# A change to a kernel

A Trainium2 kernel in Tile. Each change is traced through the code before it is run; then its result is given, and at the end why.

## The inputs

From the reference program:

~~~python
D_MODEL = 1024
BATCH = 1
SEQ = 1024
DEPTH = 1
D_MIX = D_MODEL
RET_WIDTH = D_MIX // 2
RET_HEADS = 4
RET_HEAD_DIM = RET_WIDTH // RET_HEADS
RET_CHUNK = 128
ROPE_BASE = 10000.0
SSM_WIDTH = D_MIX - RET_WIDTH
SSM_GROUP = 16
SSM_GROUPS = SSM_WIDTH // SSM_GROUP
SSM_STATE = 64
DT_MIN = 1e-3
DT_MAX = 1e-1
D_FF = 4 * D_MODEL
NORM_EPS = 1e-6
IN_COLS = 4 * RET_WIDTH + SSM_WIDTH
kernel_name = "hymba_retnet_s5_sandwich_block"
_first_inputs = setup_inputs
~~~

The reference program's inputs, by name, type and shape:

~~~text
x: float32 [1, 1024, 1024]
norm_mix_pre: float32 [1, 1024]
norm_mix_post: float32 [1, 1024]
w_in: float32 [1, 1024, 2560]
ret_gn_gain: float32 [1, 512]
ssm_lambda_re: float32 [1, 32, 64]
ssm_lambda_im: float32 [1, 32, 64]
ssm_log_dt: float32 [1, 32]
ssm_b_re: float32 [1, 32, 64, 16]
ssm_b_im: float32 [1, 32, 64, 16]
ssm_c_re: float32 [1, 32, 16, 64]
ssm_c_im: float32 [1, 32, 16, 64]
ssm_d: float32 [1, 512]
w_glu: float32 [1, 512, 1024]
w_out: float32 [1, 1024, 1024]
norm_mlp_pre: float32 [1, 1024]
norm_mlp_post: float32 [1, 1024]
w_ff1: float32 [1, 1024, 4096]
w_ff2: float32 [1, 4096, 1024]
~~~

## The kernel

This version passes the check below.

~~~python
import math
import bisect
import re
from contextlib import ExitStack
import numpy as np
import concourse.bacc as _bacc
import concourse.bass as bass
import concourse.tile as tile
from concourse import mybir
from concourse._compat import with_exitstack
from concourse.bass_utils import run_bass_kernel_spmd
from concourse.masks import make_identity
F32 = mybir.dt.float32
F32R = mybir.dt.float32r
I32 = mybir.dt.int32
AF = mybir.ActivationFunctionType
ALU = mybir.AluOpType
MUL, ADD, SUB = ALU.mult, ALU.add, ALU.subtract
PSUM = bass.MemoryType.PSUM
DRAM = bass.MemoryType.DRAM
P = 128
D = 1024
L = 1024
KB = D // P
T = 8
NCH = L // P
H = 4
G = 32
GC = 16
FB = 32
EPS = 1e-6
BUFS = {"x": 8, "rawwu": 8, "rawwqkg": 3, "rawwva": 3, "rawwvb": 3, "rawwglu": 3, "rawwo": 3,
        "raww": 4, "msq": 4, "xr": 4}
NSMALL = 1336
MAGIC = 12582912.0
LOG_GAMMA = tuple(
    float.fromhex(v)
    for v in ("-0x1.0415d8p-5", "-0x1.98ea76p-7", "-0x1.4355dcp-8", "-0x1.004016p-9")
)
@with_exitstack
def hybrid_block_kernel(ctx, tc, x, gain, wu, wv, wqkg, wglu, wout, wff1, wff2, lam, bc, dsk,
                        rope, dmask, xi, zeta, sgn, edge, out):
    nc = tc.nc
    V, S, GP, TE = nc.vector, nc.scalar, nc.gpsimd, nc.tensor
    cp = ctx.enter_context(tc.tile_pool(name="cp", bufs=1))
    u2 = ctx.enter_context(tc.tile_pool(name="u2"))
    dr = ctx.enter_context(tc.tile_pool(name="dr", bufs=1, space=DRAM))
    pa = ctx.enter_context(tc.tile_pool(name="pa", bufs=4, space=PSUM))
    pm = ctx.enter_context(tc.tile_pool(name="pm", bufs=3, space=PSUM))
    pt = ctx.enter_context(tc.tile_pool(name="pt", bufs=1, space=PSUM))
    def half(name, dt=F32, shape=(P, 512)):
        tag = re.sub("[0-9_]+", "", name)
        return u2.tile(list(shape), dt, tag=tag, name=name, bufs=BUFS.get(tag))
    def acc_ps(name, shape=(P, 512)):
        return pa.tile(list(shape), F32, tag="acc", name=name)
    def mi_ps(name, shape=(P, 512)):
        return pm.tile(list(shape), F32, tag="mi", name=name)
    small = cp.tile([P, NSMALL], F32, tag="small", name="small")
    used = [0]
    def st_ps(name):
        return pt.tile([P, 512], F32, tag="st", name=name)
    def const(name, shape, dt=F32):
        n = int(np.prod(shape[1:]))
        n8 = -(-n // 8) * 8
        o = used[0]
        used[0] += n8
        assert used[0] <= NSMALL, used[0]
        r = small[0:shape[0], o:o + n]
        if dt != F32:
            r = r.bitcast(dt)
        if len(shape) == 3:
            r = r.rearrange("p (a b) -> p a b", b=shape[2])
        return r
    rings = {}
    def ring(tag, shape, bufs):
        if tag not in rings:
            rings[tag] = [[const(f"{tag}{i}", shape) for i in range(bufs)], 0]
        r = rings[tag]
        r[1] += 1
        return r[0][r[1] % bufs]
    clock, marks, stat, last = [0.0], [], [None], [None]
    gate_info = mybir.DependencyInfo(mybir.DependencyClass.NoSync, mybir.DependencyReason.SCHED_ONLY)
    def mm(out_, lhsT, rhs, cost, **kw):
        r = TE.matmul(out_, lhsT, rhs, **kw)
        if stat[0] is not None:
            tc.add_manual_dep(r.ins, stat[0].ins.name, gate_info, reason="in order")
            stat[0] = None
        marks.append((clock[0], r.ins))
        clock[0] += cost
        return r
    def load(dst, src, lead=None):
        r = nc.sync.dma_start(dst, src)
        if lead is not None:
            i = bisect.bisect_right(marks, clock[0] - lead, key=lambda m: m[0]) - 1
            if i >= 0:
                tc.add_manual_dep(r.ins, marks[i][1].name, gate_info, reason="load no earlier")
    def split(hi, lo, src, scale=None):
        if scale is None:
            S.activation(hi, src, AF.Copy)
            V.tensor_tensor(lo, src, hi.bitcast(F32), op=SUB)
        else:
            S.activation(hi, src, AF.Copy, scale=scale)
            V.scalar_tensor_tensor(lo, src, scale, hi.bitcast(F32), op0=MUL, op1=SUB)
    def split_new(name, src, scale=None, shape=(P, 512)):
        hi, lo = half("hi_" + name, F32R, shape), half("lo_" + name, F32R, shape)
        split(hi, lo, src, scale)
        return hi, lo
    def mm3(ps, a, b, first, last):
        (ah, al), (bh, bl) = a, b
        c = 0.216 * ps.free_size() / 512
        mm(ps, ah, bh, c, start=first, stop=False)
        mm(ps, ah, bl, c, start=False, stop=False)
        mm(ps, al, bh, c, start=False, stop=last)
    hs = [slice(0, 512), slice(512, 1024)]
    def wload(name, src, lead=22.0):
        r = []
        for i in range(2):
            raw = half(f"raw_{name}_{i}")
            load(raw, src[:, hs[i]], lead)
            r.append(split_new(f"{name}_{i}", raw))
        return r
    def wblk(w, k):
        o = (k % 4) * P
        return tuple(z[:, o:o + P] for z in w[k // 4])
    gains = const("gains", [P, 36])
    load(gains, gain)
    g_pre, g_post = gains[:, 0:8], gains[:, 8:16]
    g_mpre, g_mpost = gains[:, 16:24], gains[:, 24:32]
    ones2 = const("ones2", [P, 2])
    V.memset(ones2, 1.0)
    mhalf = const("mhalf", [P, 8])
    V.memset(mhalf, -0.5)
    ident = const("ident", [P, P])
    make_identity(nc, ident)
    hT, wus, xacc = [], [], [half("xacc0"), half("xacc1")]
    def x_half(k, hf):
        xr = half(f"x_{k}{hf}")
        load(xr, x[k][:, hs[hf]])
        r = split_new(f"h{k}{hf}", xr, g_pre[:, k:k + 1])
        if k == 0:
            S.activation(xacc[hf], xr, AF.Square)
        else:
            S.activation(xr, xr, AF.Square)
            GP.tensor_tensor(xacc[hf], xacc[hf], xr, op=ADD)
        return r
    for k in range(KB):
        h0 = x_half(k, 0)
        if k % 2 == 0:
            wus += wload(f"wu{k}", wu[k // 2])
        hT.append([h0])
    for k in range(KB):
        hT[k].append(x_half(k, 1))
    lm = const("lm", [P, 3, G])
    load(lm, lam)
    sg_ = const("sgn_t", [P, 2])
    load(sg_, sgn)
    s_pm, s_mp = sg_[:, 0:1], sg_[:, 1:2]
    ed = const("ed", [GC, GC])
    load(ed, edge)
    dk = const("dk", [GC, G])
    load(dk, dsk)
    bcs = [half(f"bc{i}", shape=(P, G, GC)) for i in range(4)]
    for i in range(4):
        load(bcs[i], bc[:, i])
    a_b, b_b, a_c, b_c = bcs
    def rstd(name, sums, n):
        t = ring("rt", (P, 4), 3)[:, 0:n]
        V.tensor_scalar(t, sums, 1.0 / D, EPS, op0=MUL, op1=ADD)
        r = ring("rr", (P, 4), 4)[:, 0:n]
        GP.tensor_tensor(r, t, mhalf[:, 0:n], op=ALU.pow)
        return r
    def in_place(gen):
        n, last[0] = len(marks), None
        next(gen, None)
        stat[0] = last[0]
        if stat[0] is not None:
            tc.add_manual_dep(stat[0].ins, marks[n - 1][1].name, gate_info, reason="in order")
    def norm_sums(name, parts, n, bank=st_ps):
        ps = bank(f"ns_{name}")
        for i, a in enumerate(parts):
            for j in range(n):
                last[0] = TE.matmul(ps[:, 2 * j:2 * j + 2], a[:, j * P:(j + 1) * P], ones2,
                                    start=(i + j == 0), stop=(i == len(parts) - 1 and j == n - 1))
        return rstd(name, ps[:, 0:2 * n].rearrange("p (j two) -> p j two", two=2)[:, :, 0], n)
    def norm_bcast(name, r, n, bank=st_ps):
        pb = bank(f"nb_{name}")
        for j in range(n):
            last[0] = TE.matmul(pb[:, j * P:(j + 1) * P], r[:, j:j + 1].to_broadcast([P, P]), ident,
                                start=True, stop=True)
        return pb[:, 0:n * P]
    ud = dr.tile([T, 512, P], F32, name="ud")
    yd = dr.tile([T, GC, G, P], F32, name="yd")
    xs = dr.tile([KB, P, L], F32, name="xs")
    R, rv = [], []
    for hf in range(2):
        n64 = slice(hf * 64, hf * 64 + 64)
        pss = [acc_ps(f"u_{hf}_{b}") for b in range(4)]
        for k in range(KB):
            for b in range(4):
                mm3(pss[b], tuple(z[:, b * P:(b + 1) * P] for z in wus[k]), hT[k][hf],
                    k == 0, k == KB - 1)
        us = [half(f"us_{hf}{b}") for b in range(4)]
        for b in range(4):
            S.activation(us[b], pss[b], AF.Copy)
        rr = norm_sums(f"x{hf}", [xacc[hf]], 4)
        rv.append(rr)
        R.append(half(f"R{hf}"))
        S.activation(R[hf], norm_bcast(f"x{hf}", rr, 4), AF.Copy)
        for b in range(4):
            uT = half(f"uT_{hf}{b}", shape=(P, T, 64))
            V.tensor_tensor(uT.rearrange("p t n -> p n t"), us[b].rearrange("p (n t) -> p n t", t=T),
                            R[hf].rearrange("p (n t) -> p n t", t=T), op=MUL)
            load(ud[:, b * P:(b + 1) * P, n64].rearrange("t c n -> c t n"), uT)
    def sm(name, shape=(P, G), dt=F32):
        return const(name, shape, dt)
    def ts(o, a, s1, op0, s2=None, op1=None):
        if op1 is None:
            V.tensor_scalar(o, a, s1, None, op0=op0)
        else:
            V.tensor_scalar(o, a, s1, s2, op0=op0, op1=op1)
    def tt(o, a, b, op):
        V.tensor_tensor(o, a, b, op=op)
    def stt(o, a, s, b, op0, op1):
        V.scalar_tensor_tensor(o, a, s, b, op0=op0, op1=op1)
    def horner(q, v, cs):
        ts(q, v, cs[0], MUL)
        for c in cs[1:]:
            stt(q, q, c, v, ADD, MUL)
    def cmul(e1, e2, o_r, o_i, ar, ai, br, bi, tr, ti):
        e1.tensor_tensor(o_r, ar, br, op=MUL)
        e1.tensor_tensor(tr, ai, bi, op=MUL)
        e1.tensor_tensor(o_r, o_r, tr, op=SUB)
        e2.tensor_tensor(o_i, ar, bi, op=MUL)
        e2.tensor_tensor(ti, ai, br, op=MUL)
        e2.tensor_tensor(o_i, o_i, ti, op=ADD)
    t0, t1, t2 = sm("t0"), sm("t1"), sm("t2")
    dt_, q = sm("dt"), sm("q")
    ts(t0, lm[:, 2], -150.0, ALU.max, 100.0, ALU.min)
    ts(t1, t0, 1.0 / math.log(2.0), MUL, MAGIC, ADD)
    ts(t1, t1, MAGIC, SUB)
    ln2_hi = 0.693359375
    stt(t0, t1, -ln2_hi, t0, MUL, ADD)
    stt(t0, t1, ln2_hi - math.log(2.0), t0, MUL, ADD)
    horner(q, t0, [1.0 / math.factorial(i) for i in range(8, 0, -1)])
    ts(t1, t1, 127.0, ADD, 0.0, ALU.max)
    ts(t1, t1, 255.0, ALU.min, 8388608.0, MUL)
    ti = sm("ti", dt=I32)
    V.tensor_copy(ti, t1)
    stt(dt_, q, 1.0, ti.bitcast(F32), ADD, MUL)
    lre, e, an = sm("lre"), sm("e"), sm("an")
    ts(lre, lm[:, 0], -1e-4, ALU.min)
    lim = lm[:, 1]
    tt(t0, lre, dt_, MUL)
    ts(t0, t0, -100.0, ALU.max, 1.0 / 256.0, MUL)
    horner(e, t0, [1.0 / math.factorial(i) for i in range(7, 0, -1)])
    for _ in range(8):
        stt(e, e, 2.0, e, ADD, MUL)
    tt(an, lim, dt_, MUL)
    ts(t1, an, 1.0 / (2.0 * math.pi), MUL, MAGIC, ADD)
    ts(t1, t1, MAGIC, SUB)
    rest = 2.0 * math.pi
    for bits in (6, 14, 22):
        part = round(rest * 2.0 ** bits) / 2.0 ** bits
        stt(an, t1, -part, an, MUL, ADD)
        rest -= part
    stt(an, t1, -rest, an, MUL, ADD)
    ts(an, an, 0.25, MUL)
    tt(t0, an, an, MUL)
    sn, cm = sm("sn"), sm("cm")
    horner(q, t0, [1.0 / 362880, -1.0 / 5040, 1.0 / 120, -1.0 / 6])
    stt(sn, q, 1.0, an, ADD, MUL)
    horner(cm, t0, [-1.0 / 3628800, 1.0 / 40320, -1.0 / 720, 1.0 / 24, -0.5])
    def double_angle():
        stt(t1, cm, 1.0, sn, ADD, MUL)
        stt(cm, sn, -2.0, sn, MUL, MUL)
        ts(sn, t1, 2.0, MUL)
    double_angle()
    double_angle()
    pw, qw, vw, t8 = (half(n, shape=(P, 2, T, G)) for n in ("pw", "qw", "vw", "t8"))
    pr, pi = pw[:, 0], pw[:, 1]
    qr, qi, vr, vi = qw[:, 0], qw[:, 1], vw[:, 0], vw[:, 1]
    lb_r, lb_i = sm("lbr"), pi[:, 0]
    stt(t0, e, 1.0, cm, ADD, MUL)
    tt(lb_r, t0, e, ADD)
    stt(lb_i, e, 1.0, sn, ADD, MUL)
    ts(pr[:, 0], lb_r, 1.0, ADD)
    kr, ki = qr[:, 0], qi[:, 0]
    tt(t0, lre, lre, MUL)
    tt(t1, lim, lim, MUL)
    tt(t0, t0, t1, ADD)
    V.reciprocal(t0, t0)
    tt(t1, lb_r, lre, MUL)
    tt(t2, lb_i, lim, MUL)
    tt(t1, t1, t2, ADD)
    tt(kr, t1, t0, MUL)
    tt(t1, lb_i, lre, MUL)
    tt(t2, lb_r, lim, MUL)
    tt(t1, t1, t2, SUB)
    tt(ki, t1, t0, MUL)
    def double_up(r, i, j, w, n):
        sh = [P, n, G]
        cmul(V, V, r[:, w:w + n], i[:, w:w + n], r[:, 0:n], i[:, 0:n],
             r[:, w - 1:w].to_broadcast(sh), i[:, w - 1:w].to_broadcast(sh),
             t8[:, 0, 0:n], t8[:, 1, 0:n])
    for w in (1, 2, 4):
        double_up(pr, pi, 1, w, w)
    sh7 = [P, T - 1, G]
    cmul(V, V, qr[:, 1:T], qi[:, 1:T], pr[:, 0:T - 1], pi[:, 0:T - 1],
         qr[:, 0:1].to_broadcast(sh7), qi[:, 0:1].to_broadcast(sh7),
         t8[:, 0, 0:T - 1], t8[:, 1, 0:T - 1])
    ts(qi, qi, s_mp, MUL)
    ts(vr, pr, s_pm, MUL)
    ts(vi, pi, -1.0, MUL)
    for _ in range(3):
        stt(e, e, 2.0, e, ADD, MUL)
        double_angle()
    rho = sm("rho")
    ts(rho, e, 1.0, ADD)
    fa_r, fa_i = half("fa_r", shape=(P, 16, G)), half("fa_i", shape=(P, 16, G))
    fb = half("fb", shape=(P, 2, T, G))
    ts(t0, cm, 1.0, ADD)
    tt(t1, t0, t0, MUL)
    tt(t2, sn, sn, MUL)
    tt(t1, t1, t2, ADD)
    ts(t1, t1, -0.5, MUL, 1.5, ADD)
    tt(fa_r[:, 0], t0, t1, MUL)
    tt(t0, sn, t1, MUL)
    ts(fa_i[:, 0], t0, s_mp, MUL)
    for w in (1, 2, 4, 8):
        double_up(fa_r, fa_i, 1, w, w)
    fbr, fbi = fb[:, 0], fb[:, 1]
    V.memset(fbr[:, 0], 1.0)
    V.memset(fbi[:, 0], 0.0)
    V.tensor_copy(fbr[:, 1], fa_r[:, 15])
    V.tensor_copy(fbi[:, 1], fa_i[:, 15])
    for w, n in ((1, 1), (2, 2), (4, 2)):
        double_up(fbr[:, 1:], fbi[:, 1:], 1, w, n)
    double_up(fbr[:, 1:], fbi[:, 1:], 1, 6, 1)
    cs = half("cs", shape=(P, G, GC))
    ts(cs, a_c, s_pm, MUL)
    de = half("de", shape=(P, G, GC))
    GP.tensor_tensor(de[0:GC], dk.unsqueeze(2).to_broadcast([GC, G, GC]),
                     ed.unsqueeze(1).to_broadcast([GC, G, GC]), op=MUL)
    s3 = (P, 4, P)
    s4 = (P, 4, T, GC)
    def ssm_part(ei):
        g0 = ei * 4
        gs = slice(g0, g0 + 4)
        UT = half(f"UT{ei}", shape=s3)
        for m in range(T):
            load(UT[m * GC:(m + 1) * GC],
                 ud[T - 1 - m, ei * 64:(ei + 1) * 64, :].rearrange("(g c) n -> c g n", c=GC))
        def outer(dst, a, lr, b, li, nm):
            tmp = half(f"tmp{nm}{ei}", shape=s4)
            def bx(m):
                return m[:, gs].unsqueeze(2).to_broadcast(list(s4))
            def by(m):
                return m[:, :, gs].rearrange("p m g -> p g m").unsqueeze(3).to_broadcast(list(s4))
            V.tensor_tensor(dst, bx(a), by(lr), op=MUL)
            GP.tensor_tensor(tmp, bx(b), by(li), op=MUL)
            V.tensor_tensor(dst, dst, tmp, op=ADD)
        W = half(f"W{ei}", shape=s4)
        outer(W, a_b, qr, b_b, qi, "w")
        kt = ring("kt", (P, 4, GC), 2)
        kps = mi_ps(f"kps{ei}", (P, 4, GC))
        for g in range(4):
            TE.matmul(kps[:, g], W[:, g], cs[:, g0 + g], start=True, stop=True)
        S.activation(kt, kps, AF.Copy)
        V.tensor_tensor(kt[0:GC], kt[0:GC], de[0:GC, gs], op=ADD)
        MR = half(f"MR{ei}", shape=(P, T, 4, GC))
        GP.memset(MR, 0.0)
        for t in range(T):
            r0 = (T - 1 - t) * GC
            load(MR[r0:P, t], kt[0:P - r0])
        WT = half(f"WT{ei}", shape=s3)
        wps = mi_ps(f"wps{ei}", s3)
        for g in range(4):
            TE.transpose(wps[:, g], W[:, g].rearrange("p m c -> p (m c)"), ident)
        S.activation(WT, wps, AF.Copy)
        VV = half(f"VV{ei}", shape=s4)
        outer(VV, a_c, vr, b_c, vi, "v")
        yield
        Fr, Fi = half(f"Fr{ei}", shape=s3), half(f"Fi{ei}", shape=s3)
        A, B = half(f"A{ei}", shape=s3), half(f"B{ei}", shape=s3)
        shf = [P, 4, T, 16]
        def lowp(m):
            return m[:, :, gs].rearrange("p a g -> p g a").unsqueeze(2).to_broadcast(shf)
        def highp(m):
            return m[:, :, gs].rearrange("p a g -> p g a").unsqueeze(3).to_broadcast(shf)
        def v4(m):
            return m.rearrange("p g (b a) -> p g b a", a=16)
        cmul(V, GP, v4(Fr), v4(Fi), lowp(fa_r), lowp(fa_i), highp(fbr), highp(fbi), v4(A), v4(B))
        xps = mi_ps(f"xps{ei}", s3)
        for g in range(4):
            TE.matmul(xps[:, g], WT[:, g], UT[:, g], start=True, stop=True)
        V.tensor_tensor(A, xps, Fr, op=MUL)
        V.tensor_tensor(B[0:64], xps[64:128], Fi[64:128], op=MUL)
        V.tensor_tensor(B[64:128], xps[0:64], Fi[0:64], op=MUL)
        GP.tensor_tensor(A, A, B, op=ADD)
        yield
        for g in range(4):
            V.tensor_tensor_scan(B[:, g], rho[:, g0 + g:g0 + g + 1].to_broadcast([P, P]),
                                 A[:, g], 0.0, op0=MUL, op1=ADD)
        n1 = P - 1
        GP.tensor_tensor(A[:, :, 0:n1], B[:, :, 0:n1], Fr[:, :, 0:n1], op=MUL)
        C = half(f"C{ei}", shape=s3)
        V.tensor_tensor(C[0:64, :, 0:n1], B[64:128, :, 0:n1], Fi[64:128, :, 0:n1], op=MUL)
        V.tensor_tensor(C[64:128, :, 0:n1], B[0:64, :, 0:n1], Fi[0:64, :, 0:n1], op=MUL)
        SS = half(f"SS{ei}", shape=s3)
        V.memset(SS[:, :, 0], 0.0)
        V.tensor_tensor(SS[:, :, 1:P], A[:, :, 0:n1], C[:, :, 0:n1], op=SUB)
        MT = half(f"MT{ei}", shape=s4)
        S.activation(MT.rearrange("p g t c -> p t g c"), MR, AF.Copy)
        yps = mi_ps(f"yps{ei}", s3)
        for g in range(4):
            TE.matmul(yps[:, g], MT[:, g], UT[:, g], start=True, stop=False)
            TE.matmul(yps[:, g], VV[:, g], SS[:, g], start=False, stop=True)
        Y = half(f"Y{ei}", shape=s3)
        S.activation(Y, yps, AF.Gelu_apprx_tanh)
        load(yd[:, :, gs, :].rearrange("t c g n -> (t c) g n"), Y)
        yield
    def ssm():
        for ei in range(8):
            yield from ssm_part(ei)
    side = ssm()
    def step(n=1):
        for _ in range(n):
            next(side, None)
    vh = [None] * H
    def v_pair(pr_):
        w = wload(f"wva{pr_}", wv[2 * pr_]) + wload(f"wvb{pr_}", wv[2 * pr_ + 1])
        for h in (2 * pr_, 2 * pr_ + 1):
            vh[h] = [half(f"v_{h}{hf}", shape=s3) for hf in range(2)]
        for c in range(NCH):
            ps = acc_ps(f"v_{pr_}{c}")[:, 0:256]
            o = (c % 4) * P
            for k in range(KB):
                f = (k % 2) * 256
                mm3(ps, tuple(z[:, o:o + P] for z in hT[k][c // 4]),
                    tuple(z[:, f:f + 256] for z in w[k // 2]), k == 0, k == KB - 1)
            for i in range(2):
                S.activation(vh[2 * pr_ + i][c // 4][:, c % 4], ps[:, i * P:(i + 1) * P], AF.Copy,
                             scale=rv[c // 4][:, c % 4:c % 4 + 1])
    tabs = []
    for i in range(2):
        pair = []
        for hf in range(2):
            t = half(f"rope{i}{hf}")
            load(t, rope[:, i, hs[hf]], 20.0)
            GP.tensor_tensor(t, t, R[hf], op=MUL)
            pair.append(t)
        tabs.append(pair)
    dm, xis = half("dm", shape=(P, H, P)), half("xis", shape=(P, H, P))
    load(dm, dmask, 10.0)
    load(xis, xi, 10.0)
    zet = const("zet", [P, H])
    load(zet, zeta)
    hgain = const("hgain", [P, H])
    V.tensor_scalar(hgain, gains[:, 32:36], 0.5, None, op0=MUL)
    def proj(name, w, hf):
        ps = acc_ps(name)
        for k in range(KB):
            mm3(ps, wblk(w, k), hT[k][hf], k == 0, k == KB - 1)
        return ps
    def head_half(h, hh, qh, kh, sgt, Rs, gam):
        nm = f"{h}{hh}"
        q_, k_, v_ = qh[hh], kh[hh], vh[h][hh]
        stp = mi_ps(f"st{nm}", s3)
        for i in range(4):
            TE.matmul(stp[:, i], k_[:, i], q_[:, i], start=True, stop=True)
        smk = half(f"sm{nm}", shape=s3)
        V.tensor_tensor(smk, stp, dm[:, h].unsqueeze(1).to_broadcast(list(s3)), op=MUL)
        ktp = mi_ps(f"ktp{nm}", s3)
        kz = half(f"kz{nm}", shape=s3)
        for i in range(4):
            TE.transpose(ktp[:, i], k_[:, i], ident)
        S.activation(kz, ktp, AF.Copy, scale=zet[:, h:h + 1])
        sps = mi_ps(f"sps{nm}", s3)
        n_s = 4 - hh
        for i in range(n_s):
            TE.matmul(sps[:, i], kz[:, i], v_[:, i], start=True, stop=True)
        for i in range(n_s):
            c = hh * 4 + i
            if c == 0:
                S.activation(Rs[0][:, 0], sps[:, 0], AF.Copy)
            else:
                V.scalar_tensor_tensor(Rs[c // 4][:, c % 4], Rs[(c - 1) // 4][:, (c - 1) % 4], gam,
                                       sps[:, i], op0=MUL, op1=ADD)
        GP.tensor_tensor(q_, q_, xis[:, h].unsqueeze(1).to_broadcast(list(s3)), op=MUL)
        yield
        yps = mi_ps(f"y{nm}", s3)
        bst, mv = ring("bst", (P, 4, 6), 3), ring("mv", (P, 4, 2), 3)
        for i in range(4):
            c = hh * 4 + i
            TE.matmul(yps[:, i], smk[:, i], v_[:, i], start=True, stop=(c == 0))
            if c > 0:
                TE.matmul(yps[:, i], q_[:, i], Rs[(c - 1) // 4][:, (c - 1) % 4], start=False, stop=True)
        for i in range(4):
            V.bn_stats(bst[:, i], yps[:, i])
            V.bn_aggr(mv[:, i], bst[:, i])
        rs, nmr = ring("rs", (P, 4), 3), ring("nmr", (P, 4), 3)
        V.tensor_scalar(rs, mv[:, :, 1], EPS, None, op0=ADD)
        GP.tensor_tensor(rs, rs, mhalf[:, 0:4], op=ALU.pow)
        V.scalar_tensor_tensor(nmr, mv[:, :, 0], -1.0, rs, op0=MUL, op1=MUL)
        yn = half(f"yn{nm}", shape=s3)
        for i in range(4):
            S.activation(yn[:, i], yps[:, i], AF.Identity, bias=nmr[:, i:i + 1], scale=rs[:, i:i + 1])
        yield
        ytp = mi_ps(f"yt{nm}")
        for i in range(4):
            TE.transpose(ytp[:, i * P:(i + 1) * P], yn[:, i], ident)
        V.tensor_tensor(sgt[hh], ytp, sgt[hh], op=MUL)
        yield
    yret = [None] * H
    queue, flight = [], []
    qkv = {}
    def tick():
        step(1)
        pstep(1)
    def gate_unit(h, w):
        sgt = []
        for hf in range(2):
            tick()
            ps = proj(f"pg{h}{hf}", w, hf)
            a, b = half(f"ga{h}{hf}"), half(f"gb{h}{hf}")
            V.tensor_tensor(a, ps, R[hf], op=MUL)
            S.activation(b, a, AF.Tanh, scale=0.5)
            V.scalar_tensor_tensor(a, b, 1.0, a, op0=ADD, op1=MUL)
            sgt.append(a)
        yret[h] = sgt
    def qk_unit(h, j, w):
        pair = []
        for hf in range(2):
            nm = f"{h}{j}{hf}"
            tick()
            ps = proj(f"pj{nm}", w, hf)
            a, b = half(f"ra{nm}", shape=s3), half(f"rb{nm}")
            af = a.rearrange("p c i -> p (c i)")
            V.tensor_tensor(af, ps, tabs[0][hf], op=MUL)
            V.tensor_tensor(b[0:64], ps[64:128], tabs[1][hf][64:128], op=MUL)
            V.tensor_tensor(b[64:128], ps[0:64], tabs[1][hf][0:64], op=MUL)
            GP.tensor_tensor(af, af, b, op=ADD)
            pair.append(a)
        qkv[h, j] = pair
    def retain(h):
        Rs = [half(f"Rs{h}{hf}", shape=s3) for hf in range(2)]
        gam = float(np.exp(np.float64(np.float32(P) * np.float32(LOG_GAMMA[h]))))
        for hh in range(2):
            queue.append(head_half(h, hh, qkv[h, 0], qkv[h, 1], yret[h], Rs, gam))
    def pstep(n=1):
        for _ in range(n):
            if queue:
                flight.append(queue.pop(0))
            for g in reversed(list(flight)):
                if next(g, "end") == "end":
                    flight.remove(g)
    units = [(gate_unit, h, 3 * h + 2) for h in range(H)]
    units += [(qk_unit, h, 3 * h + j) for h in range(H) for j in range(2)]
    wn = wload(f"wqkg{units[0][2]}", wqkg[units[0][2]])
    for i, (fn, h, wi) in enumerate(units):
        w = wn
        if i + 1 < len(units):
            wn = wload(f"wqkg{units[i + 1][2]}", wqkg[units[i + 1][2]])
        if fn is gate_unit:
            gate_unit(h, w)
        else:
            qk_unit(h, wi % 3, w)
        if i == 7:
            v_pair(0)
            retain(0)
            retain(1)
    step(100)
    v_pair(1)
    retain(2)
    retain(3)
    ysp = []
    for qd in range(4):
        pair = []
        for hf in range(2):
            t = half(f"ysT{qd}{hf}", shape=(P, T, 64))
            for g in range(8):
                load(t[g * GC:(g + 1) * GC],
                     yd[:, :, qd * 8 + g, hf * 64:hf * 64 + 64].rearrange("t c n -> c t n"))
            pair.append(split_new(f"s{qd}{hf}", t.rearrange("p t n -> p n t"), None, (P, 64, T)))
        ysp.append([tuple(z.rearrange("p n t -> p (n t)") for z in a) for a in pair])
    ymix, wos = [None] * KB, []
    for j in range(4):
        w = wload(f"wglu{j}", wglu[j])
        gl = []
        for hf in range(2):
            pstep(1)
            pab = []
            for ab in range(2):
                ps = acc_ps(f"gl{j}{hf}{ab}")
                for k in range(4):
                    mm3(ps, wblk(w, ab * 4 + k), ysp[k][hf], k == 0, k == 3)
                pab.append(ps)
            th = half(f"gth{j}{hf}")
            S.activation(th, pab[1], AF.Tanh, scale=0.5)
            V.scalar_tensor_tensor(th, th, 1.0, pab[0], op0=ADD, op1=MUL)
            gl.append(split_new(f"g{j}{hf}", th, 0.5))
        ymix[4 + j] = gl
        for b in (2 * j, 2 * j + 1):
            wos.append(wload(f"wo{b}", wout[b]))
    pstep(20)
    for b in range(H):
        ymix[b] = [split_new(f"r{b}{hf}", yret[b][hf], hgain[:, b:b + 1]) for hf in range(2)]
    h2 = [[], []]
    R2 = [half("R2_0"), half("R2_1")]
    def mix_half(hf):
        sqa, mx = None, []
        for b in range(KB):
            ps = acc_ps(f"mx{hf}{b}")
            for k in range(KB):
                mm3(ps, wblk(wos[b], k), ymix[k][hf], k == 0, k == KB - 1)
            m = half(f"mxs{hf}{b}")
            S.activation(m, ps, AF.Copy, scale=g_post[:, b:b + 1])
            mx.append(m)
            sq = half(f"msq{hf}{b}")
            S.activation(sq, ps, AF.Square)
            if sqa is None:
                sqa = sq
            elif b < KB - 1:
                GP.tensor_tensor(sqa, sqa, sq, op=ADD)
            yield
        rb = half(f"rb_m{hf}")
        S.activation(rb, norm_bcast(f"m{hf}", norm_sums(f"m{hf}", [sqa, sq], 4), 4), AF.Copy)
        acc = None
        for b in range(KB):
            xr = half(f"xr{hf}{b}")
            load(xr, x[b][:, hs[hf]], 10.0)
            m = mx[b]
            (GP if b % 4 == 3 else V).tensor_tensor(m, m, rb, op=MUL)
            V.tensor_tensor(xr, m, xr, op=ADD)
            load(xs[b][:, hs[hf]], xr)
            h2[hf].append(split_new(f"h2_{hf}{b}", xr, g_mpre[:, b:b + 1]))
            S.activation(xr, xr, AF.Square)
            if acc is None:
                acc = xr
            else:
                GP.tensor_tensor(acc, acc, xr, op=ADD)
            if b % 2 == 1:
                yield
        S.activation(R2[hf], norm_bcast(f"h{hf}", norm_sums(f"h{hf}", [acc], 4), 4), AF.Copy)
        yield
    m0, m1 = mix_half(0), mix_half(1)
    for _ in range(KB):
        next(m0)
    next(m1)
    next(m1)
    for _ in range(KB - 2):
        next(m0, None)
        next(m1)
    for _ in m0:
        pass
    for _ in m1:
        pass
    CB = 2
    NC = FB // CB
    macc = [[half(f"macc{hf}{b}") for b in range(KB)] for hf in range(2)]
    w1s, w2s, acts = {}, {}, {}
    def ff1(c, hf):
        if c not in w1s:
            w1s[c] = [wload(f"w1_{f}", wff1[f]) for f in range(c * CB, (c + 1) * CB)]
        for i in range(CB):
            for _ in range(2):
                if c + 2 >= NC and hf == 1 and ending:
                    next(ending[0][0], None)
            f = c * CB + i
            ps = mi_ps(f"f1_{f}{hf}")
            for k in range(KB):
                mm3(ps, wblk(w1s[c][i], k), h2[hf][k], k == 0, k == KB - 1)
            rl = half(f"rl{f}{hf}")
            V.scalar_tensor_tensor(rl, ps, 0.0, R2[hf], op0=ALU.max, op1=MUL)
            hi, lo = half(f"ah{f}{hf}", F32R), half(f"al{f}{hf}", F32R)
            S.activation(hi, rl, AF.Square)
            GP.tensor_tensor(rl, rl, rl, op=MUL)
            V.tensor_tensor(lo, rl, hi.bitcast(F32), op=SUB)
            acts[(f, hf)] = (hi, lo)
    ending = []
    def pump(b):
        if ending and b in ending[0][1]:
            in_place(ending[0][0])
    def ff2(c, hf, parts=((0, 512),), n=1):
        for cc in range(c, c + n):
            if cc not in w2s:
                w2s[cc] = [wload(f"w2_{f}", wff2[f]) for f in range(cc * CB, (cc + 1) * CB)]
        for a0, a1 in parts:
            sl = slice(a0, a1)
            for b in range(KB):
                pump(b)
                ps = acc_ps(f"f2_{c}{hf}{b}_{a0}")[:, 0:a1 - a0]
                for i in range(n * CB):
                    mm3(ps, wblk(w2s[c + i // CB][i % CB], b),
                        tuple(z[:, sl] for z in acts[(c * CB + i, hf)]), i == 0, i == n * CB - 1)
                m = macc[hf][b][:, sl]
                if c == 0:
                    S.activation(m, ps, AF.Copy)
                else:
                    V.tensor_tensor(m, m, ps, op=ADD)
            if c + n == NC:
                while ending:
                    if next(ending[0][0], "end") == "end":
                        ending.pop(0)
                at = (0, 2, 4, 5, 6, 7) if hf == 0 else (0, 1, 2, 3, 4, 5)
                ending.append((final(hf, sl), at))
    def final(hf, sl):
        w = sl.stop - sl.start
        n = w // P
        last = hf == 1 and sl.stop == 512
        o = slice(hf * 512 + sl.start, hf * 512 + sl.stop)
        nb = 512 // w
        acc, sqs, xrs = None, [], []
        for b in range(0, KB, nb):
            xr = half(f"x1_{hf}{b}_{sl.start}", shape=(P, nb, w))
            load(xr, xs[b:b + nb, :, o].rearrange("b p c -> p b c"), 15.0)
            xrs.append(xr)
        for b in range(KB):
            sq = half(f"fsq{hf}{b}_{sl.start}")[:, 0:w]
            S.activation(sq, macc[hf][b][:, sl], AF.Square)
            if 0 < b < KB - (2 if last else 1):
                (V if hf == 1 else GP).tensor_tensor(sqs[0], sqs[0], sq, op=ADD)
            else:
                sqs.append(sq)
        yield
        nm = f"f{hf}_{sl.start}"
        r = norm_sums(nm, sqs, n, mi_ps)
        yield
        pb = norm_bcast(nm, r, n, mi_ps)
        rb = half(f"rb_{nm}")[:, 0:w]
        S.activation(rb, pb, AF.Copy)
        yield
        for b in range(KB):
            m = macc[hf][b][:, sl]
            g = g_mpost[:, b:b + 1]
            xr = xrs[b // nb][:, b % nb]
            if b in (1, 3, 5):
                S.activation(m, m, AF.Copy, scale=g)
                GP.tensor_tensor(m, m, rb, op=MUL)
                GP.tensor_tensor(xr, xr, m, op=ADD)
            else:
                V.scalar_tensor_tensor(m, m, g, pb, op0=MUL, op1=MUL)
                V.tensor_tensor(xr, xr, m, op=ADD)
            if b % nb == nb - 1:
                b0 = b - nb + 1
                q = nc.scalar if last and b % 4 == 3 else nc.sync
                q.dma_start(out[b0:b + 1, :, o].rearrange("b p c -> p b c"), xrs[b // nb])
            if b % 2 == 1:
                yield
    for item in ((ff1, 0, 0), (ff1, 1, 0), (ff2, 0, 0), (ff1, 0, 1), (ff1, 1, 1), (ff2, 0, 1)):
        item[0](*item[1:])
    for c in range(1, NC - 3):
        ff1(c + 1, 0)
        ff1(c + 1, 1)
        ff2(c, 0)
        ff2(c, 1)
    w, y, z = NC - 3, NC - 2, NC - 1
    for item in ((ff1, y, 0), (ff2, w, 0), (ff1, z, 0), (ff2, w, 1), (ff2, y, 0, ((0, 512),), 2),
                 (ff1, y, 1), (ff1, z, 1), (ff2, y, 1, ((0, 256), (256, 512)), 2)):
        item[0](*item[1:])
    for _ in ending[0][0]:
        pass
def _constants():
    j = np.arange(L)
    pos = j.astype(np.float32)
    inv = (10000.0 ** (-np.arange(64) / 64.0)).astype(np.float32)
    ang = (pos[None, :] * inv[:, None]).astype(np.float32).astype(np.float64)
    cos, sin = np.cos(ang), np.sin(ang)
    rope = np.stack([np.concatenate([cos, cos]), np.concatenate([sin, -sin])], axis=1)
    i = np.arange(P)
    loc = i.astype(np.float64)
    lg = np.array(LOG_GAMMA, np.float64)
    scale = 128.0 ** -0.5
    diff = loc[None, :] - loc[:, None]
    dmask = np.where(diff[:, None, :] >= 0,
                     np.exp(np.maximum(diff, 0.0)[:, None, :] * lg[None, :, None]), 0.0) * scale
    xi = np.broadcast_to(np.exp((loc + 1.0)[None, None, :] * lg[None, :, None]), (P, H, P))
    zeta = np.exp((P - 1 - loc)[:, None] * lg[None, :]) * scale
    sgn = np.ones((P, 2))
    sgn[64:, 0] = -1.0
    sgn[:64, 1] = -1.0
    return [np.ascontiguousarray(a, dtype=np.float32)
            for a in (rope, dmask, xi, zeta, sgn, np.eye(GC))]
def _arrays(x, norm_mix_pre, norm_mix_post, w_in, ret_gn_gain, ssm_lambda_re, ssm_lambda_im,
            ssm_log_dt, ssm_b_re, ssm_b_im, ssm_c_re, ssm_c_im, ssm_d, w_glu, w_out,
            norm_mlp_pre, norm_mlp_post, w_ff1, w_ff2):
    def cont(a):
        return np.ascontiguousarray(a)
    def col_blocks(w):
        r, c = w.shape
        return cont(w.reshape(r // P, P, c // P, P).transpose(2, 1, 0, 3).reshape(c // P, P, r))
    def row_pairs(w):
        return cont(w.reshape(4, 2, P, 512).transpose(0, 2, 1, 3).reshape(4, P, 1024))
    def row_quads(w):
        q = w.reshape(2, 4, P, 2, 256).transpose(3, 0, 2, 1, 4)
        return cont(q.reshape(4, P, 1024))
    def per_block(g):
        return g.reshape(-1, P).T
    xT = cont(np.asarray(x)[0].T.reshape(KB, P, L))
    gain = cont(np.concatenate([per_block(np.asarray(g)[0]) for g in (
        norm_mix_pre, norm_mix_post, norm_mlp_pre, norm_mlp_post, ret_gn_gain)], axis=1))
    w = np.asarray(w_in)[0]
    wu, wv = row_pairs(w[:, 2048:]), row_quads(w[:, 1024:1536])
    qkg = np.stack([col_blocks(w[:, o:o + 512]) for o in (0, 512, 1536)], axis=1)
    wqkg = cont(qkg.reshape(12, P, 1024))
    wg = np.asarray(w_glu)[0].reshape(4, P, 2, 4, P)
    wglu = cont(wg.transpose(3, 1, 2, 0, 4).reshape(4, P, 1024))
    wout = col_blocks(np.asarray(w_out)[0])
    wff1 = col_blocks(np.asarray(w_ff1)[0])
    wff2 = cont(np.asarray(w_ff2)[0].reshape(FB, P, D))
    def dup(a):
        return np.concatenate([a, a], axis=0)
    re, im = np.asarray(ssm_lambda_re)[0].T, np.asarray(ssm_lambda_im)[0].T
    ldt = np.broadcast_to(np.asarray(ssm_log_dt)[0][None, :], (64, G))
    lam = cont(np.stack([dup(re), dup(im), dup(ldt)], axis=1))
    br, bi = (np.asarray(b)[0].transpose(1, 0, 2) for b in (ssm_b_re, ssm_b_im))
    cr, ci = (np.asarray(c)[0].transpose(2, 0, 1) for c in (ssm_c_re, ssm_c_im))
    bc = cont(np.stack([np.concatenate(p, axis=0) for p in
                        ((br, bi), (bi, br), (cr, ci), (ci, cr))], axis=1))
    dsk = cont(np.asarray(ssm_d)[0].reshape(G, GC).T)
    return [xT, gain, wu, wv, wqkg, wglu, wout, wff1, wff2, lam, bc, dsk] + _constants()
NAMES = ("x", "gain", "wu", "wv", "wqkg", "wglu", "wout", "wff1", "wff2", "lam", "bc", "dsk",
         "rope", "dmask", "xi", "zeta", "sgn", "edge")
def kernel(x, norm_mix_pre, norm_mix_post, w_in, ret_gn_gain, ssm_lambda_re, ssm_lambda_im,
           ssm_log_dt, ssm_b_re, ssm_b_im, ssm_c_re, ssm_c_im, ssm_d, w_glu, w_out,
           norm_mlp_pre, norm_mlp_post, w_ff1, w_ff2):
    arrays = _arrays(x, norm_mix_pre, norm_mix_post, w_in, ret_gn_gain, ssm_lambda_re,
                     ssm_lambda_im, ssm_log_dt, ssm_b_re, ssm_b_im, ssm_c_re, ssm_c_im, ssm_d,
                     w_glu, w_out, norm_mlp_pre, norm_mlp_post, w_ff1, w_ff2)
    nc = _bacc.Bacc("TRN2", target_bir_lowering=False, num_devices=1)
    aps = {n: nc.dram_tensor(f"{n}_dram", a.shape, F32, kind="ExternalInput").ap()
           for n, a in zip(NAMES, arrays)}
    out = nc.dram_tensor("out_0_dram", (KB, P, L), F32, kind="ExternalOutput").ap()
    with tile.TileContext(nc, schedule_with_timeline_sim=True, auto_bufs=True) as tc:
        hybrid_block_kernel(tc, *(aps[n] for n in NAMES), out)
    nc.finalize()
    r = run_bass_kernel_spmd(nc, [{f"{n}_dram": a for n, a in zip(NAMES, arrays)}], core_ids=[0])
    o = np.asarray(r.results[0]["out_0_dram"])
    return np.ascontiguousarray(o.reshape(D, L).T[None])
~~~

## The check

Each version is built for the chip and then run in the instruction-level simulator with its race detector on. The run must end, and the outputs must be finite and agree with the reference within bounds. A version can fail by a data race, a semaphore race, a deadlock, NaN or inf, wrong values, a read of memory that it has not written, or a refusal by the build. The simulator fills memory that was never written with NaN and refuses most reads of bytes that still belong to an earlier tile. Tile gives a tile its slot at its first write; tiles of one tag take their slots in the order in which the code first writes them, while other ready work may be reordered; a deadlock over slots is found when the kernel is built. The race detector takes semaphore waits and drains, with what follows from them, as order. Queue order serves between TensorE's matmuls and transposes, except in the row-tile case below; on another engine it does not order a compute instruction's write after an earlier compute instruction's read, whatever the distance. It also counts as data races, when nothing orders them, two engines on one PSUM bank and 32-partition quadrant, reads included; two matmuls from different row tiles of one tiling mode into one bank and quadrant; and two Pool instructions in which different Q7 cores both read or both write the same 16 partitions, the cores being counted from each operand's start partition. A wait on an engine's compute instruction covers its earlier compute instructions. Most reads of SBUF or PSUM bytes last written under another tensor's name are refused, padding included.

## Change 1, to the kernel above

~~~diff
--- before.py
+++ after.py
@@ -620,11 +620,14 @@
             S.activation(sq, ps, AF.Square)
             if sqa is None:
                 sqa = sq
-            elif b < KB - 1:
+            else:
                 GP.tensor_tensor(sqa, sqa, sq, op=ADD)
             yield
+        r = norm_sums(f"m{hf}", [sqa], 4)
+        yield
         rb = half(f"rb_m{hf}")
-        S.activation(rb, norm_bcast(f"m{hf}", norm_sums(f"m{hf}", [sqa, sq], 4), 4), AF.Copy)
+        S.activation(rb, norm_bcast(f"m{hf}", r, 4), AF.Copy)
+        yield
         acc = None
         for b in range(KB):
             xr = half(f"xr{hf}{b}")
@@ -641,20 +644,16 @@
                 GP.tensor_tensor(acc, acc, xr, op=ADD)
             if b % 2 == 1:
                 yield
-        S.activation(R2[hf], norm_bcast(f"h{hf}", norm_sums(f"h{hf}", [acc], 4), 4), AF.Copy)
+        r = norm_sums(f"h{hf}", [acc], 4)
+        yield
+        S.activation(R2[hf], norm_bcast(f"h{hf}", r, 4), AF.Copy)
         yield
     m0, m1 = mix_half(0), mix_half(1)
     for _ in range(KB):
         next(m0)
-    next(m1)
-    next(m1)
-    for _ in range(KB - 2):
-        next(m0, None)
+    for _ in range(KB):
         next(m1)
-    for _ in m0:
-        pass
-    for _ in m1:
-        pass
+        in_place(m0)
     CB = 2
     NC = FB // CB
     macc = [[half(f"macc{hf}{b}") for b in range(KB)] for hf in range(2)]
@@ -666,6 +665,10 @@
             for _ in range(2):
                 if c + 2 >= NC and hf == 1 and ending:
                     next(ending[0][0], None)
+            if hf == 0 and c < 2:
+                in_place(m1)
+            if c == 0 and hf == 1:
+                in_place(m1)
             f = c * CB + i
             ps = mi_ps(f"f1_{f}{hf}")
             for k in range(KB):
@@ -688,6 +691,8 @@
         for a0, a1 in parts:
             sl = slice(a0, a1)
             for b in range(KB):
+                if c == 0 and hf == 0 and b % 4 == 2:
+                    in_place(m1)
                 pump(b)
                 ps = acc_ps(f"f2_{c}{hf}{b}_{a0}")[:, 0:a1 - a0]
                 for i in range(n * CB):
~~~

### Trace

1. Hunks in order.
 - `mix_half`, sums: the b = 7 square now joins `sqa` on Pool (tag `msq`, 4 slots). `norm_sums` takes `[sqa]` alone, and its result `r` crosses a new yield. A second new yield follows the copy into `rb_m{hf}`. PSUM tag `st`, one slot.
 - `mix_half`, tail: the `h{hf}` sums and the broadcast into `R2[hf]` are split by a yield.
 - Driver: eight trips of `next(m1)` then `in_place(m0)`. The loops that ran `m0` and `m1` to their ends are removed.
 - `ff1`: one `in_place(m1)` per i when hf is 0 and c < 2, and one per i when c is 0 and hf is 1.
 - `ff2`: `in_place(m1)` at b = 2 and 6 when c = 0 and hf = 0.

2. Sums. `norm_sums(..., [sqa], 4)` has one part. At i=0, j=0 start is true, and at j=3 stop is true. The pair columns 0:8 are each covered. The square of b = 7 was formerly a second part and is now added by `GP.tensor_tensor(sqa, sqa, sq, op=ADD)`, an SBUF-only operation, legal on Pool. The total is the same up to rounding. Is the `start` flag only on j=0 still enough? It clears the written bits over the whole bank on the quadrants written; later j columns find clear bits and overwrite, as the Trainium skill's PSUM page states. Nothing is lost here.

3. Numbering the resumptions of one `mix_half`. #1 to #8: the products of b = 0..7, one yield each. #9: `norm_sums` for m. #10: `norm_bcast` and the copy to `rb`. #11: b = 0,1 of the second loop; #12: 2,3; #13: 4,5; #14: 6,7. #15: `norm_sums` for h. #16: `S.activation(R2[hf], norm_bcast(...), AF.Copy)`. A seventeenth would end the generator.

4. m0. `for _ in range(KB): next(m0)` gives #1 to #8. Eight `in_place(m0)` give #9 to #16. First trip: sums m; second: broadcast; third: h2[0] entries 0 and 1; sixth: entries 6 and 7; last: R2[0]. So before `ff1(0, 0)`, h2[0] has eight entries and R2[0] has been written. The half-0 side closes.

5. m1 in the driver loop: #1 to #8. Its products read `ymix[k][1]` and `wos`, all produced earlier. At trip 1, `next(m1)` writes its first `msq` tile while m0's `sqa` still lives: one long tile plus the current ones against four slots, and m0's is last read at its #9 in the same trip. The count fits.

6. The single `st` bank. Order written: ns m0, nb m0, ns h0, nb h0, ns m1, nb m1, ns h1, nb h1. Each ns is read by `rstd` in the same resumption, and each nb by the copy in the same resumption. No later st tile is written before the previous one's reader in the code, so there is no slot cycle.

7. Could `in_place` form a dependency cycle? `n` is taken before the resumption, so the statistic's last matmul depends on `marks[n-1]`, an earlier product. The next `mm` depends on that statistic. At m0's #16, `stat[0]` is set, and `in_place(m1)` at the first trip of `ff1(0, 0)` overwrites it before any `mm`; that drops a scheduling hint only, since data order comes from the tiles. A resumption without matmuls leaves `last[0]` None and skips the edge. All edges run forward in the code.

8. m1 afterwards. The driver tuple begins (ff1,0,0), (ff1,1,0), (ff2,0,0), (ff1,0,1). `CB` is 2, and the new calls in `ff1` sit at the level of the `i` loop, outside `for _ in range(2)`.
 - `ff1(0, 0)`: i=0 gives #9, i=1 gives #10.
 - `ff1(1, 0)`: #11, #12.
 - `ff2(0, 0)`: one part, b=2 gives #13, b=6 gives #14. `ending` is empty, so `pump` adds nothing.
 - `ff1(0, 1)`: i=0 gives #15, i=1 gives #16.

9. Are the half-1 inputs complete when `ff1(0, 1)` reads them? `mm3(ps, wblk(...), h2[hf][k], ...)` needs h2[1][0..7], appended by #14. That closes without an index error.

10. Is R2[1] written before its first read? At i=0 of `ff1(0, 1)`, f=0: `in_place(m1)` runs #15, only the `norm_sums` for h1. Then come 24 matmuls, then `V.scalar_tensor_tensor(rl, ps, 0.0, R2[hf], op0=ALU.max, op1=MUL)` with hf=1. The only writer of R2[1] is the ACT copy in #16, reached at i=1. The line `R2 = [half("R2_0"), half("R2_1")]` merely makes the handle; no memset or DMA fills it. So f=0 reads the tile before any write of it in the code.

11. Could Tile order the later write before that read? Dependencies are tracked in code order, so the copy at #16 comes as a write after a read of R2[1], not as its source. A slot comes only with the first write, so the f=0 read names a tile with no content of its own. Whatever bytes stand there are unwritten, or belong to an earlier tile of tag `R` (R0 or R1). At f=1 and later, the read does follow the write.

12. Remaining places. `r` across the yield for m1: ring `rr` has four entries; between #9 and #10, and between #15 and #16, no other `rstd` runs, so it is intact. `rb` and `mx` live longer across `ff1` and `ff2` work; how `auto_bufs` sizes those tags is not shown, so no space total can be formed. `xr` for half 1 keeps `acc` plus transient tiles in four slots, with readers written in the same trip. #16 is the last resumption needed, so leaving the generator unfinished drops no work.

13. Weighing. The arithmetic, PSUM use and scheduling edges hold. The schedule of m1 is one resumption late: R2[1] is read by f=0, half 1, one trip before its first write, on every schedule. The forecast is a refused read of memory not written under that tile. A builder stop over a tile without a slot is the lesser possibility, as is NaN reaching a value first.

Verdict before the run: it reads memory that it has not written, or goes out of bounds (chance of passing: 3 in 100).

### Result

The version read memory that it had not written, or went out of bounds.

~~~text
RuntimeError: Attempt to read data for sbuf tensor R2_1_3789 (id: 559) accessed memory that's potentially conflicting with
  - hi_wo7_1_3752 (line 53, id: 540)
~~~

## Trying a fix

Step 10 found it: R2_1_3789 (id 559) is `R2[1]`, read at f=0 of `ff1(0, 1)` before its copy. The conflicting hi_wo7_1_3752 (line 53, id 540) is the high part of `wout` block 7, half 1; step 11 guessed tag `R`.

~~~diff
--- before.py
+++ after.py
@@ -692,5 +692,5 @@
             sl = slice(a0, a1)
             for b in range(KB):
-                if c == 0 and hf == 0 and b % 4 == 2:
+                if c == 0 and hf == 0 and b in (2, 4, 6):
                     in_place(m1)
                 pump(b)
~~~

Calls at b = 2, 4 and 6 give #13, #14 and #15, so i=0 of `ff1(0, 1)` runs #16 before f=0 reads `R2[1]`. At i=1 the generator ends and `in_place` takes the default, with `stat[0]` None. The `st` writes keep their order and `xr` keeps its count. The remaining risk is a second fault, in space or slots, of the longer-lived `rb` and `mxs` tiles. Chance of passing: 88 in 100.

The patched version passed the check.

The pass confirms that #16 now comes before f=0 of `ff1(0, 1)`, and that space and slots, which the forecast feared, hold; it was not run on a chip. The patch cures the fault. It gives up little: the h sums stand two product groups of `ff2(0, 0)` earlier, and the call at i=1 now only ends `m1`. A third call within `ff1(1, 0)` would be another place to mend.

## Why change 1 failed

A tile must be written, in code order, before it is read: Tile takes dependencies in that order, so a later write comes after the read instead of feeding it. The rule that bytes of an earlier tile may not be read comes from the stated check; the order comes from the code. Before the change `for _ in m1: pass` finished `m1` before any `ff1`.

The fault is real and not only a rule of the simulator: by the code, f=0 of half 1 would be scaled by bytes that are not R2[1], so its values would be wrong on a chip too. It was not run on one.

The trace in hindsight. The forecast of the trace was right. Step 10, resting on the counts in steps 3, 5 and 8, decided it.

Step 11 is false in "or belong to an earlier tile of tag `R` (R0 or R1)": the tile named in the message has, by the `re.sub` line, the tag `hiwo`, not `R`.

The result settles the doubt in step 13: the build did not stop over the slotless read, and the refusal of the read came before any reported NaN. The space question in step 12 rested on the unseen sizing by `auto_bufs`; the patched version was built and passed, so it fitted.

To carry over. When a generator that writes a tile is spread over a consumer's loops, count its resumptions up to the one that writes the tile and check that this one comes before the consumer's first read, not one trip later.
